# Two-layer block: pooling, sparse attention and memory branches, gated and merged

A Trainium2 kernel in Tile, and a series of changes to it. Each change is traced through the code, then its result is given.

The kernel runs `DEPTH` = 2 layers over 512 tokens of width 1024, with operands split into `hi` and `lo` F32R parts so that in most places three matmuls stand for one fp32 product. TensorE accumulates into eight PSUM banks under the tags `pj`, `at`, `tr` and `pv`; ScalarE and VectorE evacuate and split, and GpSimd works only on SBUF. Most weights arrive by DMA in `wraw` and are split into `whi` and `wlo`, and nearly all 2 KiB intermediates share the `s2` tag with `N_S2` = 52 slots. The `g1` gate and `az` projections use `quad`, a seven-product block scheme whose input sums come from `halves`. The tile framework derives semaphore waits from tile accesses, and `tc.issue_after` only adds issue order.

## The inputs

The reference program's inputs, by name, type and shape:

~~~text
x: float32 [1, 512, 1024]
mem: float32 [1, 256, 1024]
norm_g: float32 [2, 1024]
w_in: float32 [2, 1024, 7752]
pool_w: float32 [2, 4, 128, 128]
pool_scale: float32 [2, 512]
mem_norm_g: float32 [2, 1024]
w_mem_kv: float32 [2, 1024, 1024]
w_branch: float32 [2, 3, 512, 1024]
w_out: float32 [2, 1024, 1024]
rel_bias: float32 [32, 8]
final_g: float32 [1024]
~~~

## The kernel

This version passes the check below.

~~~python
from contextlib import ExitStack
import numpy as np
import concourse.bass as bass
import concourse.tile as tile
from concourse import mybir
from concourse.masks import make_identity
from concourse._compat import with_exitstack
F32 = mybir.dt.float32
F32R = mybir.dt.float32r
AF = mybir.ActivationFunctionType
ALU = mybir.AluOpType
AX = mybir.AxisListType
PSUM = bass.MemoryType.PSUM
DRAM = bass.MemoryType.DRAM
P = 128
D = 1024
S = 512
M = 256
DEPTH = 2
KT = D // P
H = 8
DH = 64
MH = 4
TOPK = 128
NQ = S // P
EPS = 1e-6
NEG = -1e30
TAKEN = -3e38
ATTN_SCALE = 64 ** -0.5
IDX_W_SCALE = (64 ** -0.5) * (8 ** -0.5)
MEM_SCALE = 128 ** -0.5
NREL = 640
C_PU, C_PZ, C_AQ, C_AK, C_AV, C_AZ = 0, 512, 1024, 1536, 2048, 2560
C_IQ, C_IK, C_MQ, C_MZ, C_G = 3072, 3584, 3656, 4168, 4680
TILED = (("iq", C_IQ, 4), ("mq", C_MQ, 4), ("pu", C_PU, 4), ("aq", C_AQ, 4), ("ak", C_AK, 4),
         ("mz", C_MZ, 4), ("pz", C_PZ, 4), ("g0", C_G, 8), ("g2", C_G + 2048, 8))
QUADS = (("az", C_AZ, 1), ("g1", C_G + 1024, 2))
TILE_AT = {}
_n = 0
for _name, _c, _k in TILED:
    TILE_AT[_name] = _n
    _n += _k
N_TILED = _n
QUAD_AT = {}
_n = 0
for _name, _c, _k in QUADS:
    QUAD_AT[_name] = _n
    _n += _k
G_NORM, G_MEM, G_POOL, G_FINAL = 0, 8, 16, 40
@with_exitstack
def kernel_body(
    ctx: ExitStack,
    tc: tile.TileContext,
    xT: bass.AP,
    memT: bass.AP,
    small: bass.AP,
    w_tiled: bass.AP,
    w_quad: bass.AP,
    w_idx: bass.AP,
    w_av: bass.AP,
    w_pool: bass.AP,
    w_mk: bass.AP,
    w_mv: bass.AP,
    w_br: bass.AP,
    w_out: bass.AP,
    rel_bias: bass.AP,
    onehot: bass.AP,
    out: bass.AP,
):
    nc = tc.nc
    V, A, G, T = nc.vector, nc.scalar, nc.gpsimd, nc.tensor
    cpool = ctx.enter_context(tc.tile_pool(name="cpool", bufs=1))
    keep = ctx.enter_context(tc.tile_pool(name="keep", bufs=1))
    wpool = ctx.enter_context(tc.tile_pool(name="wpool", bufs=3))
    work = ctx.enter_context(tc.tile_pool(name="work", bufs=2))
    dram = ctx.enter_context(tc.tile_pool(name="dram", bufs=1, space=DRAM))
    psum = ctx.enter_context(tc.tile_pool(name="psum", bufs=1, space=PSUM))
    count = [0]
    on_pe, on_pool, on_act, on_dve, on_sp = [], [], [], [], []
    def matmul(*a, **kw):
        on_pe[:] = [T.matmul(*a, **kw)]
    def behind_pe():
        return tc.issue_after(on_pe[0].ins)
    def nm(base):
        count[0] += 1
        return f"{base}_{count[0]}"
    N_S2 = 52
    SH1, PUMP1, PUMP2 = 0, 2, 9
    IQ_AT = (2, 3)
    MS = (2, 4, 5)
    def s2(base, dt=F32, shape=(P, S)):
        return work.tile(list(shape), dt, tag="s2", name=nm(base), bufs=N_S2)
    def wide(base):
        return work.tile([P, 1280], F32, tag="wide", name=nm(base), bufs=3)
    def small_tile(base, shape, dt=F32, bufs=6):
        return work.tile(list(shape), dt, tag=base, name=nm(base), bufs=bufs)
    PSUM_BUFS = {"pj": 3, "at": 2, "tr": 2, "pv": 1}
    def bank(tag, shape=(P, S)):
        return psum.tile(list(shape), F32, tag=tag, name=nm(tag), bufs=PSUM_BUFS[tag])
    def pj():
        return bank("pj")
    ident = cpool.tile([P, P], F32, tag="ident", name="ident")
    make_identity(nc, ident)
    ones = cpool.tile([P, 1], F32, tag="ones", name="ones")
    G.memset(ones, 1.0)
    mhalf = cpool.tile([P, 4], F32, tag="mhalf", name="mhalf")
    G.memset(mhalf, -0.5)
    warm = cpool.tile([P, 4], F32, tag="warm", name="warm")
    mask0 = cpool.tile([P, P], F32, tag="mask0", name="mask0")
    G.memset(mask0, 0.0)
    G.memset(mask0[0:64, 64:128], NEG)
    gains = cpool.tile([P, 48], F32, tag="gains", name="gains")
    edge = cpool.tile([P, 4, 16], F32, tag="edge", name="edge")
    for g in range(4):
        w = 2 << g
        for t in range(16):
            G.memset(edge[:, g, t:t + 1], float(np.float32(w) / np.float32(min(t + 1, w))))
    h_hi = [keep.tile([P, S], F32R, tag=f"hh{k}", name=f"hh{k}") for k in range(KT)]
    h_lo = [keep.tile([P, S], F32R, tag=f"hl{k}", name=f"hl{k}") for k in range(KT)]
    mem_row = cpool.tile([P, M], F32, tag="mem_row", name="mem_row")
    mem_col = cpool.tile([P, 4], F32, tag="mem_col", name="mem_col")
    pool_share = [0, 0]
    def sub_lo(out_lo, src, hi):
        pool_share[0] += pool_share[1]
        eng = V
        if pool_share[0] >= 4:
            pool_share[0] -= 4
            eng = G
        eng.tensor_sub(out_lo, src, hi)
    def split(hi, lo, src):
        A.copy(hi, src)
        return V.tensor_sub(lo, src, hi)
    def split_scaled(hi, lo, src, scale):
        on_act[:] = [A.mul(hi, src, scale)]
        return V.scalar_tensor_tensor(lo, src, scale, hi.bitcast(F32), op0=ALU.mult, op1=ALU.subtract)
    def chunk(src, n=1024, eng=None):
        return split_chunk(raw_chunk(src, n), n, eng)
    def raw_tile():
        return wpool.tile([P, 1024], F32, tag="wraw", name=nm("wraw"), bufs=5)
    def raw_chunk(src, n=1024):
        raw = raw_tile()
        nc.sync.dma_start(raw[:, :n], src)
        return raw
    def split_chunk(raw, n=1024, eng=None):
        hi = wpool.tile([P, 1024], F32R, tag="whi", name=nm("whi"), bufs=3)
        lo = wpool.tile([P, 1024], F32R, tag="wlo", name=nm("wlo"), bufs=3)
        A.copy(hi[:, :n], raw[:, :n])
        if eng is None:
            sub_lo(lo[:, :n], raw[:, :n], hi[:, :n])
        else:
            eng.tensor_sub(lo[:, :n], raw[:, :n], hi[:, :n])
        return hi, lo
    def mm3(ps, w_hi, w_lo, r_hi, r_lo, start, stop):
        matmul(ps, w_hi, r_hi, start=start, stop=False)
        matmul(ps, w_hi, r_lo, start=False, stop=False)
        matmul(ps, w_lo, r_hi, start=False, stop=stop)
    def mm3v(ps, t_hi, t_lo, w_hi, w_lo, start, stop):
        matmul(ps, t_hi, w_hi, start=start, stop=False)
        matmul(ps, t_hi, w_lo, start=False, stop=False)
        matmul(ps, t_lo, w_hi, start=False, stop=stop)
    def project(c, r_hi, r_lo, nk=KT, off=0, m=P, c0=0, n=S, out=None):
        hi, lo = c
        ps = pj() if out is None else out
        for k in range(nk):
            a = slice(off + k * m, off + k * m + m)
            mm3(ps[:m, :n], hi[:, a], lo[:, a], r_hi[k][:, c0:c0 + n], r_lo[k][:, c0:c0 + n],
                k == 0, k == nk - 1)
        return ps
    def tiled(l, name, i, c0=0, n=S, out=None):
        return project(chunk(w_tiled[l, TILE_AT[name] + i]), h_hi, h_lo, c0=c0, n=n, out=out)
    HALF = S // 2
    def halves(x, hi, lo):
        ts = {n: [] for n in ("t1", "t2", "t3", "t4")}
        for kp in range(2):
            f = {n: s2("tf", shape=(P, 2, HALF)) for n in ts}
            for a in range(2):
                x1, x2 = x[2 * kp + a], x[2 * kp + a + 4]
                b11, b12, b21, b22 = x1[:, :HALF], x1[:, HALF:], x2[:, :HALF], x2[:, HALF:]
                t1, t2, t3, t4 = (f[n][:, a, :] for n in ("t1", "t2", "t3", "t4"))
                G.tensor_sub(t1, b12, b11)
                G.tensor_sub(t3, b22, b12)
                G.tensor_sub(t2, b22, t1)
                G.tensor_sub(t4, b21, t2)
            for n in ts:
                th = s2("th", F32R, (P, 2, HALF))
                tl = s2("tl", F32R, (P, 2, HALF))
                split(th, tl, f[n])
                ts[n] += [(th[:, a, :], tl[:, a, :]) for a in range(2)]
        for n, k0, c0 in (("b11", 0, 0), ("b21", 4, 0), ("b22", 4, HALF)):
            ts[n] = [(hi[k][:, c0:c0 + HALF], lo[k][:, c0:c0 + HALF]) for k in range(k0, k0 + 4)]
        return ts
    def quad(src, b):
        m = {}
        o = [None] * 4
        def product(ps, w, name, first):
            hi, lo = w
            for k in range(4):
                r_hi, r_lo = b[name][k]
                for a in range(2):
                    c = slice((4 * a + k) * P, (4 * a + k + 1) * P)
                    d = ps[:, a * HALF:(a + 1) * HALF]
                    for i, (x, y) in enumerate(((hi, r_hi), (hi, r_lo), (lo, r_hi))):
                        matmul(d, x[:, c], y, start=first and k == 0 and a == 0 and i == 0,
                               stop=k == 3 and i == 2, skip_group_check=True)
        def p1():
            m["11"] = raw_chunk(src[0])
            w = split_chunk(m["11"], eng=V)
            m["r1"] = pj()
            product(m["r1"], w, "b11", True)
            m["s1"] = s2("s1")
            A.copy(m["s1"], m["r1"])
        def p5():
            m["21"], m["22"] = raw_chunk(src[1]), raw_chunk(src[2])
            m["S1"] = raw_tile()
            G.tensor_add(m["S1"], m["21"], m["22"])
            w = split_chunk(m["S1"], eng=V)
            m["r2"] = pj()
            product(m["r2"], w, "t1", True)
            m["s5"] = s2("s5")
            V.tensor_add(m["s5"], m["r2"], m["s1"])
        def p6():
            G.tensor_sub(m["21"], m["11"], m["21"])
            G.tensor_sub(m["11"], m["S1"], m["11"])
            w = split_chunk(m["11"], eng=V)
            m["r3"] = pj()
            product(m["r3"], w, "t2", True)
            m["u2"] = s2("u2")
            V.tensor_add(m["u2"], m["r3"], m["s1"])
        def p2():
            m["12"] = raw_chunk(src[3])
            w = split_chunk(m["12"], eng=V)
            product(m["r1"], w, "b21", False)
            for a in range(2):
                o[a] = s2("c")
                A.copy(o[a][:, :HALF], m["r1"][:, a * HALF:(a + 1) * HALF])
        def p7():
            w = split_chunk(m["21"], eng=V)
            product(m["r3"], w, "t3", False)
            for a in range(2):
                c = slice(a * HALF, (a + 1) * HALF)
                o[2 + a] = s2("c")
                V.tensor_add(o[2 + a][:, HALF:], m["r3"][:, c], m["s5"][:, c])
        def p3():
            G.tensor_sub(m["12"], m["12"], m["11"])
            w = split_chunk(m["12"], eng=V)
            product(m["r2"], w, "b22", False)
            for a in range(2):
                c = slice(a * HALF, (a + 1) * HALF)
                V.tensor_add(o[a][:, HALF:], m["r2"][:, c], m["u2"][:, c])
        def p4():
            w = split_chunk(m["22"], eng=V)
            product(m["r3"], w, "t4", False)
            for a in range(2):
                c = slice(a * HALF, (a + 1) * HALF)
                V.tensor_add(o[2 + a][:, :HALF], m["r3"][:, c], m["s1"][:, c])
        return [p1, p5, p6, p2, p7, p3, p4], o
    def quad_now(src, b, between=()):
        steps, o = quad(src, b)
        between = list(between)
        for f in steps:
            f()
            if between:
                between.pop(0)()
        return o
    def square_sums(col, sq, nb, start, stop):
        for b in range(nb):
            matmul(col[:, b:b + 1], sq[:, b * P:(b + 1) * P], ones, start=start and b == 0, stop=stop,
                     skip_group_check=True)
    def rstd_cols(col, nb, r):
        v = small_tile("rs_v", [P, 4])
        V.tensor_scalar(v[:, :nb], col[:, :nb], 1.0 / D, EPS, op0=ALU.mult, op1=ALU.add)
        on_pool[:] = [G.tensor_tensor(r[:, :nb], v[:, :nb], mhalf[:, :nb], op=ALU.pow)]
    def spread(r, nb):
        pb = bank("at")
        for b in range(nb):
            matmul(pb[:, b * P:(b + 1) * P], r[:, b:b + 1].to_broadcast([P, P]), ident,
                     start=True, stop=True)
        return pb
    def norm_add(sums, k, xk, n=S, apart=KT - 1):
        sq = s2("sq")[:, :n]
        on_act[:] = [A.activation(sq, xk, AF.Square)]
        last = on_act[0]
        if k not in (0, apart):
            last = V.tensor_add(sums[0], sums[0], sq)
        else:
            sums.append(sq)
        return last
    def norm_cols(sums, nb=NQ):
        col = bank("tr")
        for i, sq in enumerate(sums):
            square_sums(col, sq, nb, i == 0, i == len(sums) - 1)
        r = small_tile("rs_r", [P, 4])
        rstd_cols(col, nb, r)
        return r
    hfs = []
    def norm_x(l, x, pb):
        hfs.clear()
        for k in range(KT):
            hf = s2("hf")
            g = 20 * l + G_NORM + k
            V.scalar_tensor_tensor(hf, x[k], gains[:, g:g + 1], pb, op0=ALU.mult, op1=ALU.mult)
            A.copy(h_hi[k], hf)
            V.tensor_sub(h_lo[k], hf, h_hi[k])
            hfs.append(hf)
    def load_mem(ks=range(0, KT, 2)):
        ms = []
        for k in ks:
            t = s2("mem", shape=(P, 2, M))
            on_sp[:] = [nc.sync.dma_start(t, memT[k * P:(k + 2) * P, :].rearrange("(a p) m -> p a m", p=P))]
            ms.append(t)
        return ms
    def mem_parts(l, m, k):
        hi = s2("memh", F32R, (P, 2, M))
        lo = s2("meml", F32R, (P, 2, M))
        for a in range(2):
            g = 20 * l + G_MEM + k + a
            on_dve[:] = [split_scaled(hi[:, a, :], lo[:, a, :], m[:, a, :], gains[:, g:g + 1])]
        return [hi[:, 0, :], hi[:, 1, :]], [lo[:, 0, :], lo[:, 1, :]]
    def parts(base):
        return (work.tile([P, 1408], F32R, tag="pth", name=nm(base + "h"), bufs=2),
                work.tile([P, 1408], F32R, tag="ptl", name=nm(base + "l"), bufs=2))
    def next_mem(l):
        mh, ml = [], []
        for k in range(0, KT, 4):
            m = wide("mem")[:, :4 * M].rearrange("p (a m) -> p a m", m=M)
            nc.sync.dma_start(m, memT[k * P:(k + 4) * P, :].rearrange("(a p) m -> p a m", p=P))
            hi, lo = parts("mem")
            for a in range(4):
                c = slice(a * M, a * M + M)
                g = 20 * l + G_MEM + k + a
                split_scaled(hi[:, c], lo[:, c], m[:, a, :], gains[:, g:g + 1])
                mh.append(hi[:, c])
                ml.append(lo[:, c])
        return mh, ml
    def mem_k(l, h, mh, ml, c, banks):
        if h % 2 == 0:
            banks.append(pj())
        project(c, mh, ml, n=M, out=banks[-1][:, h % 2 * M:h % 2 * M + M])
    def mem_k_norm(banks):
        fs = []
        for ps in banks:
            fs.append(s2("mkf", shape=(P, 2, M)))
            V.tensor_mul(fs[-1], ps.rearrange("p (a m) -> p a m", a=2),
                         mem_row[:, None, :].to_broadcast([P, 2, M]))
        return fs
    def mem_k_end(fs):
        mk = []
        for f in fs:
            hi = s2("mkh", F32R, (P, 2, M))
            lo = s2("mkl", F32R, (P, 2, M))
            split(hi, lo, f)
            mk += [(hi[:, 0, :], lo[:, 0, :]), (hi[:, 1, :], lo[:, 1, :])]
        return mk
    def mem_v(l, c, b, mh, ml, part, pv):
        hi, lo = part
        for a in range(2):
            k = 2 * c + a
            w = slice(a * 512, a * 512 + 512)
            tk = slice(b * P, b * P + P)
            mm3v(pv[b], mh[k][:, tk], ml[k][:, tk], hi[:, w], lo[:, w], k == 0, k == KT - 1)
    def mem_v_end(pv):
        mv = []
        for b in range(2):
            hi = s2("mvh", F32R)
            lo = s2("mvl", F32R)
            split_scaled(hi, lo, pv[b], mem_col[:, b:b + 1])
            mv.append((hi, lo))
        return mv
    nc.scalar.dma_start(gains, small)
    A.activation(warm, mhalf, AF.Square)
    raw = raw_tile()
    hi, lo = (wpool.tile([P, 1024], F32R, tag=g, name=nm(g), bufs=3) for g in ("whi", "wlo"))
    mem0, mh, ml = [], [], []
    for i in range(2):
        c = slice(i * 512, (i + 1) * 512)
        mem0 += load_mem((4 * i,))
        nc.sync.dma_start(raw[:, c], w_mk[0, 0, :, c])
        mem0 += load_mem((4 * i + 2,))
        for k in (4 * i, 4 * i + 2):
            a, b = mem_parts(0, mem0[k // 2], k)
            mh += a
            ml += b
            if k == 4 * i:
                A.copy(hi[:, c], raw[:, c])
                V.tensor_sub(lo[:, c], raw[:, c], hi[:, c])
    first = [(hi, lo)]
    with tc.issue_after(on_sp[0].ins), tc.issue_after(on_act[0].ins), tc.issue_after(on_dve[0].ins):
        first += [chunk(w_mk[0, 1], eng=V)]
    sq = []
    for k in range(0, KT, 2):
        sq.append(s2("sq", shape=(P, 2, M)))
        G.tensor_mul(sq[-1], mem0[k // 2], mem0[k // 2])
        if k > 0:
            G.tensor_add(sq[0], sq[0], sq[-1])
    x = [s2("x") for _ in range(KT)]
    def load_x(*ks):
        for k in ks:
            last = nc.sync.dma_start(x[k], xT[k * P:(k + 1) * P, :])
        return tc.issue_after(last.ins)
    sums = []
    with load_x(0, 1):
        first.append(chunk(w_mk[0, 2], eng=V))
        behind = load_x(2, 3, 4)
    for k in range(3):
        norm_add(sums, k, x[k])
    with behind, tc.issue_after(on_act[0].ins):
        first.append(chunk(w_mk[0, 3], eng=V))
        behind = load_x(5, 6, 7)
    for k in range(3, 7):
        last = norm_add(sums, k, x[k])
    norm_add(sums, 7, x[7])
    banks, pv = [], [pj(), bank("pv")]
    mem_k(0, 0, mh, ml, first[0], banks)
    for h in (1, 2):
        with behind_pe():
            mem_k(0, h, mh, ml, first[h], banks)
    with behind_pe():
        col = bank("tr")
        for a in range(2):
            square_sums(col, sq[0][:, a, :], 2, a == 0, a == 1)
    with behind, tc.issue_after(last.ins), tc.issue_after(on_act[0].ins):
        rstd_cols(col, 2, mem_col)
        parts_v = [chunk(w_mv[0, c], eng=V) for c in range(2)]
    with behind_pe():
        mem_k(0, 3, mh, ml, first[3], banks)
    with behind_pe():
        r = norm_cols(sums)
    with behind_pe():
        mem_v(0, 0, 0, mh, ml, parts_v[0], pv)
    with behind_pe():
        pb = spread(r, NQ)
    with behind_pe():
        V.tensor_copy(mem_row, spread(mem_col, 2)[:, :M])
    with behind_pe():
        mem_v(0, 0, 1, mh, ml, parts_v[0], pv)
    mkf = mem_k_norm(banks)
    with tc.issue_after(on_pool[0].ins):
        parts_v += [chunk(w_mv[0, c], eng=G) for c in (2, 3)]
    with behind_pe():
        for c in range(1, 4):
            for b in range(2):
                mem_v(0, c, b, mh, ml, parts_v[c], pv)
    norm_x(0, x, pb)
    mk = mem_k_end(mkf)
    mv = mem_v_end(pv)
    bias_one = dram.tile([H, NREL], F32, name="bias_one")
    bias_row = dram.tile([H, P, NREL], F32, name="bias_row")
    x1 = dram.tile([D, S], F32, name="x1")
    def bias_heads():
        oh = wide("oh")[:32, :NREL]
        br = wide("br")[:H, :NREL]
        rb = small_tile("rb", [32, H], bufs=1)
        nc.sync.dma_start(oh, onehot)
        nc.sync.dma_start(rb, rel_bias)
        for i in range(2):
            c = slice(i * 320, (i + 1) * 320)
            ps = bank("at")
            matmul(ps[:H, :320], rb, oh[:, c], start=True, stop=True)
            A.copy(br[:, c], ps[:H, :320])
        nc.sync.dma_start(bias_one, br)
    def bias_rows():
        for h in range(H):
            nc.sync.dma_start(bias_row[h], bass.AP(tensor=bias_one.tensor, offset=bias_one.offset + h * NREL,
                                                   ap=[[0, P], [1, NREL]]))
    def rel_tile(h):
        e = s2("rel")
        nc.sync.dma_start(e, bass.AP(tensor=bias_row.tensor, offset=bias_row.offset + h * P * NREL + 127,
                                     ap=[[NREL - 1, P], [1, 512]]))
        return e
    background = []
    def pump(n, behind):
        n = min(n, len(background))
        if n:
            with tc.issue_after(behind.ins):
                for _ in range(n):
                    background.pop(0)()
    for l in range(DEPTH):
        pool_share[1] = 1
        ps = project(chunk(w_idx[l], 8 * 72, eng=G), h_hi, h_lo, m=72)
        ik_hi = s2("ikh", F32R)
        ik_lo = s2("ikl", F32R)
        for o in (0, 64):
            A.copy(ik_hi[o:o + 64, :], ps[0:64, :])
            V.tensor_sub(ik_lo[o:o + 64, :], ps[0:64, :], ik_hi[0:64, :])
        iw_row = s2("iwr")
        A.mul(iw_row[0:8, :], ps[64:72, :], IDX_W_SCALE)
        iw = small_tile("iw", [P, 3, 8], bufs=2)
        pt = bank("tr")
        for b in range(3):
            T.transpose(pt[:, b * 8:b * 8 + 8], iw_row[0:8, (b + 1) * P:(b + 2) * P], ident[0:8, 0:8])
        V.tensor_copy(iw.rearrange("p a b -> p (a b)"), pt[:, :24])
        def stack_pair(ps, n, scale=None):
            out2 = []
            for e in range(2):
                t = s2("stk", F32R)
                a, b = slice(64 * e, 64 * e + 64), slice(64 - 64 * e, 128 - 64 * e)
                if scale is None:
                    A.copy(t[a, :n], ps[a, :n])
                    V.tensor_sub(t[b, :n], ps[a, :n], t[a, :n])
                else:
                    A.mul(t[a, :n], ps[a, :n], scale)
                    V.scalar_tensor_tensor(t[b, :n], ps[a, :n], scale, t[a, :n].bitcast(F32),
                                           op0=ALU.mult, op1=ALU.subtract)
                out2.append(t)
            return out2
        iq = []
        for i in range(4):
            iq += stack_pair(tiled(l, "iq", i, c0=P, n=S - P, out=bank("at") if i in IQ_AT else None), S - P)
        vt = []
        pv = [pj(), pj(), pj(), bank("pv")]
        def values(c, i, part):
            hi, lo = part
            b, a = divmod(i, 2)
            k = 2 * c + a
            w = slice(a * 512, a * 512 + 512)
            tk = slice(b * P, b * P + P)
            mm3v(pv[b], h_hi[k][:, tk], h_lo[k][:, tk], hi[:, w], lo[:, w], k == 0, k == KT - 1)
        score = {}
        def index_score(qb, h):
            n = (qb + 1) * P
            if h == 0:
                score[qb] = s2("acc")
            acc = score[qb][:, :n]
            ps = bank("at")
            q = iq[h][:, (qb - 1) * P:qb * P]
            matmul(ps[:, :n], q, ik_hi[:, :n], start=True, stop=False)
            matmul(ps[:, :n], q, ik_lo[:, :n], start=False, stop=True)
            r = s2("relu")
            A.activation(r[:, :n], ps[:, :n], AF.Relu)
            w = iw[:, qb - 1, h:h + 1]
            if h == 0:
                V.tensor_scalar(acc, r[:, :n], w, None, op0=ALU.mult)
            else:
                V.scalar_tensor_tensor(acc, r[:, :n], w, acc, op0=ALU.mult, op1=ALU.add)
            if h == 7:
                G.memset(acc[0:64, n - 64:n], NEG)
        part = chunk(w_av[l, 0])
        for i in range(8):
            values(0, i, part)
        if l == 0:
            bias_heads()
        for qb in range(1, NQ):
            part = chunk(w_av[l, qb])
            for h in range(8):
                index_score(qb, h)
                values(qb, h, part)
        for b in range(NQ):
            t2 = []
            for g in range(2):
                t = s2("v", F32R, (P, 4, P))
                src = pv[b][:, g * 256:(g + 1) * 256].rearrange("p (h d) -> p h d", d=DH)
                A.copy(t[:, :, 0:64], src)
                V.tensor_sub(t[:, :, 64:128], src, t[:, :, 0:64])
                t2.append(t)
            vt.append(t2)
        hb = halves(hfs, h_hi, h_lo)
        def topk_round(qb, r):
            n = (qb + 1) * P
            a = score[qb]
            m8 = small_tile("m8", [P, 8])
            V.max(m8, a[:, :n])
            V.match_replace(out=a[:, :n], in_to_replace=m8, in_values=a[:, :n], imm_value=TAKEN)
        def mask_of(qb):
            n = (qb + 1) * P
            a = score[qb]
            V.tensor_scalar(a[:, :n], a[:, :n], TAKEN, NEG, op0=ALU.not_equal, op1=ALU.mult)
            G.memset(a[0:64, n - 64:n], NEG)
        for r in range(TOPK // 8):
            for qb in (1, 2, 3):
                background.append(lambda qb=qb, r=r: topk_round(qb, r))
        for qb in (1, 2, 3):
            background.append(lambda qb=qb: mask_of(qb))
        def to_keys(col_of, kb, qbs, col0, hi, lo):
            pt = bank("tr")
            for i, qb in enumerate(qbs):
                T.transpose(pt[:, i * P:(i + 1) * P], col_of(qb, kb), ident)
            n = len(qbs) * P
            A.copy(hi[:, col0:col0 + n], pt[:, :n])
            V.tensor_sub(lo[:, col0:col0 + n], pt[:, :n], hi[:, col0:col0 + n])
        y, yh, yl = {}, {}, {}
        mqs, pms, mps = {}, {}, {}
        def mq_tile(h):
            hi = s2("mqh", F32R)
            lo = s2("mql", F32R)
            mqs[h] = hi, lo
            return split(hi, lo, tiled(l, "mq", h, out=bank("at") if h == 0 else None))
        def mem_soft(h):
            mq_hi, mq_lo = mqs.pop(h)
            st = small_tile("mst", [P, 4, 4], bufs=4)
            pms[h] = []
            for g in range(2):
                ps = bank("at")
                for a in range(2):
                    tk = slice((2 * g + a) * P, (2 * g + a + 1) * P)
                    o = ps[:, a * M:(a + 1) * M]
                    matmul(o, mq_hi[:, tk], mk[h][0], start=True, stop=False)
                    matmul(o, mq_hi[:, tk], mk[h][1], start=False, stop=False)
                    matmul(o, mq_lo[:, tk], mk[h][0], start=False, stop=True)
                V.tensor_reduce(st[:, 0, 2 * g:2 * g + 2], ps.rearrange("p (a m) -> p a m", a=2),
                                op=ALU.max, axis=AX.X)
                V.tensor_scalar(st[:, 1, 2 * g:2 * g + 2], st[:, 0, 2 * g:2 * g + 2], -MEM_SCALE, None,
                                op0=ALU.mult)
                pp = s2("pm")
                for a in range(2):
                    i = 2 * g + a
                    A.activation(pp[:, a * M:(a + 1) * M], ps[:, a * M:(a + 1) * M], AF.Exp,
                                 bias=st[:, 1, i:i + 1], scale=MEM_SCALE, accum_out=st[:, 2, i:i + 1])
                V.reciprocal(st[:, 3, 2 * g:2 * g + 2], st[:, 2, 2 * g:2 * g + 2])
                for a in range(2):
                    i = 2 * g + a
                    V.tensor_scalar(pp[:, a * M:(a + 1) * M], pp[:, a * M:(a + 1) * M],
                                    st[:, 3, i:i + 1], None, op0=ALU.mult)
                    pms[h].append(pp[:, a * M:(a + 1) * M])
        def mem_turn(h):
            pm = pms.pop(h)
            hi, lo = parts("pm")
            for mb in range(2):
                to_keys(lambda qb, kb: pm[qb][:, kb * P:(kb + 1) * P], mb, range(NQ), mb * S, hi, lo)
            mps[h] = hi, lo
        def mem_mix(h):
            hi, lo = mps.pop(h)
            ps = bank("pv")
            for mb in range(2):
                w = slice(h * P, h * P + P)
                c = slice(mb * S, mb * S + S)
                mm3(ps, mv[mb][0][:, w], mv[mb][1][:, w], hi[:, c], lo[:, c], mb == 0, mb == 1)
            t = s2("ym")
            A.copy(t, ps)
            y["m", h] = t
        pw = s2("pw", shape=(P, 4, P))
        nc.sync.dma_start(pw, w_pool[l].rearrange("p (g d) -> p g d", g=4))
        pw_hi = s2("pwh", F32R, (P, 4, P))
        pw_lo = s2("pwl", F32R, (P, 4, P))
        A.copy(pw_hi, pw)
        G.tensor_sub(pw_lo, pw, pw_hi)
        pools, pls = {}, {}
        def pool_tile(g):
            ps = tiled(l, "pu", g)
            u = wide("pu")
            G.memset(u[:, 0:16], 0.0)
            A.copy(u[:, 16:16 + S], ps)
            uw = s2("uw")
            A.mul(uw, ps, float(2 << g))
            cur = u
            step = 1
            for i in range(g + 1):
                nxt = wide("ps")
                if i < g:
                    G.memset(nxt[:, 0:16], 0.0)
                G.tensor_add(nxt[:, 16:16 + S], cur[:, 16:16 + S], cur[:, 16 - step:16 + S - step])
                cur = nxt
                step *= 2
            G.tensor_mul(cur[:, 16:32], cur[:, 16:32], edge[:, g, :])
            d = s2("pd")
            G.tensor_sub(d, cur[:, 16:16 + S], uw)
            pools[g] = d
        def pool_split(g):
            hi = s2("plh", F32R)
            lo = s2("pll", F32R)
            pls[g] = hi, lo
            split_scaled(hi, lo, pools.pop(g), 1.0 / (2 << g))
        def pool_mix(g):
            hi, lo = pls.pop(g)
            ps = bank("pv")
            mm3(ps, pw_hi[:, g, :], pw_lo[:, g, :], hi, lo, True, True)
            t = s2("yp")
            A.mul(t, ps, gains[:, 20 * l + G_POOL + g:20 * l + G_POOL + g + 1])
            y["p", g] = t
        def z_tile(b, i, ps=None):
            if ps is None:
                ps = tiled(l, b + "z", i)
            t = s2("z")
            A.activation(t, ps, AF.Tanh, scale=0.5)
            V.scalar_tensor_tensor(t, t, 1.0, ps, op0=ALU.add, op1=ALU.mult)
            V.tensor_mul(t, t, y.pop((b, i)))
            yh[b, i] = s2("yh", F32R)
            yl[b, i] = s2("yl", F32R)
            return split_scaled(yh[b, i], yl[b, i], t, 0.5)
        acc, gate = {}, {}
        mg_hi, mg_lo = {}, {}
        def gate_tile(bi, j):
            ps = tiled(l, f"g{bi}", j)
            s = s2("sg")
            A.activation(s, ps, AF.Tanh, scale=0.5)
            gate[bi, j] = s
        def branch_tile(bi, jp):
            b = "pam"[bi]
            c = chunk(w_br[l, bi, jp])
            for a in range(2):
                j = 2 * jp + a
                s = gate.pop((bi, j))
                ps = project(c, [yh[b, i] for i in range(4)], [yl[b, i] for i in range(4)], nk=4, off=a * 512)
                last = V.scalar_tensor_tensor(s, s, 1.0, ps, op0=ALU.add, op1=ALU.mult)
                if j not in acc:
                    acc[j] = s
                else:
                    G.tensor_add(acc[j], acc[j], s)
            return last
        def merge(j):
            mg_hi[j] = s2("mgh", F32R)
            mg_lo[j] = s2("mgl", F32R)
            split_scaled(mg_hi[j], mg_lo[j], acc[j], 0.5)
        def branch_units(bi):
            out = []
            for jp in range(4):
                out += [lambda j=2 * jp + a: gate_tile(bi, j) for a in range(2)]
                out.append(lambda jp=jp: branch_tile(bi, jp))
            return out
        qs, khs, kls = {}, {}, {}
        def q_pair(i):
            qs[2 * i], qs[2 * i + 1] = stack_pair(tiled(l, "aq", i), S, ATTN_SCALE)
        def k_pair(i):
            ps = tiled(l, "ak", i)
            for e in range(2):
                kh = s2("kh", F32R)
                kl = s2("kl", F32R)
                a, b = slice(64 * e, 64 * e + 64), slice(64 - 64 * e, 128 - 64 * e)
                A.copy(kh[a, :], ps[a, :])
                A.copy(kh[b, :], ps[a, :])
                V.tensor_sub(kl[a, :], ps[a, :], kh[a, :])
                V.tensor_sub(kl[b, :], ps[a, :], kh[a, :])
                khs[2 * i + e], kls[2 * i + e] = kh, kl
        probs, pts = {}, {}
        Q_COL = (0, 128, 384, 768)
        def bias_of(h):
            rel = rel_tile(h)
            p = wide("p")
            for qb in range(NQ):
                n = (qb + 1) * P
                mb = mask0 if qb == 0 else score[qb]
                G.tensor_add(p[:, Q_COL[qb]:Q_COL[qb] + n], rel[:, 512 - n:512], mb[:, :n])
            probs[h] = p
        def soft(h, qbs):
            p = probs[h]
            st = small_tile("ast", [P, 3, 4], bufs=6)
            for qb in qbs:
                n = (qb + 1) * P
                nn = max(n, 256)
                ps = bank("at")
                q = qs[h][:, qb * P:(qb + 1) * P]
                matmul(ps[:, :nn], q, khs[h][:, :nn], start=True, stop=False)
                matmul(ps[:, :nn], q, kls[h][:, :nn], start=False, stop=True)
                pq = p[:, Q_COL[qb]:Q_COL[qb] + n]
                V.tensor_tensor_reduce(out=pq, in0=ps[:, :n], in1=pq, op0=ALU.add, op1=ALU.min,
                                       scale=-1.0, scalar=3e38, accum_out=st[:, 0, qb:qb + 1])
                A.activation(pq, pq, AF.Exp, bias=st[:, 0, qb:qb + 1], scale=-1.0,
                             accum_out=st[:, 1, qb:qb + 1])
                V.reciprocal(st[:, 2, qb:qb + 1], st[:, 1, qb:qb + 1])
                V.tensor_scalar(pq, pq, st[:, 2, qb:qb + 1], None, op0=ALU.mult)
        KEY_COL = (0, 512, 896, 1152)
        def turn(h, kbs):
            p = probs[h]
            if h not in pts:
                pts[h] = parts("pt")
                for t in pts[h]:
                    G.memset(t[:, 1152:1280].bitcast(F32), 0.0)
            hi, lo = pts[h]
            def col_of(qb, kb):
                c = Q_COL[qb] + kb * P
                return p[:, c:c + P]
            for kb in kbs:
                to_keys(col_of, kb, range(kb, NQ), (0, 512, 896, 1280)[kb], hi, lo)
        def mix(h):
            hi, lo = pts.pop(h)
            ps = bank("pv")
            e = h % 2
            for kb in range(NQ):
                q0 = min(kb, 2) * P
                w = vt[kb][h // 4][:, h % 4, :]
                for part in (hi, lo):
                    matmul(ps[:, q0:S], w, part[:, KEY_COL[kb]:KEY_COL[kb] + S - q0],
                             start=kb == 0 and part is hi, stop=kb == NQ - 1 and part is lo)
            if e == 0:
                y["a", h // 2] = s2("ya")
            t = s2("yt")
            a, b = slice(64 * e, 64 * e + 64), slice(64 - 64 * e, 128 - 64 * e)
            A.copy(t[a, :], ps[b, :])
            V.tensor_add(y["a", h // 2][a, :], ps[a, :], t[a, :])
        pool_share[1] = SH1
        units, after = [], {}
        for i in range(4):
            units += [lambda i=i: mq_tile(i), lambda i=i: pool_tile(3 - i)]
            for n, f in ((MS[0], lambda i=i: mem_soft(i)), (MS[1], lambda i=i: mem_turn(i)), (MS[2], lambda i=i: mem_mix(i)),
                         (4, lambda i=i: pool_split(3 - i)), (6, lambda i=i: pool_mix(3 - i))):
                after.setdefault(2 * i + n, []).append(f)
        units += [lambda b=b, i=i: z_tile(b, 3 - i if b == "p" else i) for b in "mp" for i in range(4)]
        for n, u in enumerate(units):
            for f in after.get(n, ()):
                f()
            last = u()
            if last:
                pump(PUMP1, last)
        if l == 0:
            bias_rows()
        for f in branch_units(0):
            last = f()
            if last:
                pump(PUMP2, last)
        q_pair(0)
        k_pair(0)
        while background:
            background.pop(0)()
        bias_of(0)
        pool_share[1] = 0
        fill = branch_units(2)
        def filler(i, pair):
            if i % 2 == 0 and i < 6:
                pair(i // 2 + 1)
            elif fill:
                fill.pop(0)()
        for i in range(H + 1):
            if i < H:
                soft(i, (0, 1))
                if i + 1 < H:
                    bias_of(i + 1)
            filler(i, q_pair)
            if i < H:
                soft(i, (2, 3))
            if i > 1:
                mix(i - 2)
            if i > 0:
                turn(i - 1, (0, 1))
            filler(i, k_pair)
            if i > 0:
                turn(i - 1, (2, 3))
        filler(H + 1, None)
        mix(H - 1)
        while fill:
            fill.pop(0)()
        between = [lambda i=i, c=c: z_tile("a", i, c)
                   for i, c in enumerate(quad_now(w_quad[l, QUAD_AT["az"]], hb))]
        for q in range(2):
            if q == 1 and l + 1 < DEPTH:
                mh, ml = next_mem(l + 1)
            for i, c in enumerate(quad_now(w_quad[l, QUAD_AT["g1"] + q], hb, between)):
                A.activation(c, c, AF.Tanh, scale=0.5)
                gate[1, 4 * q + i] = c
            between = ()
            for jp in (2 * q, 2 * q + 1):
                branch_tile(1, jp)
                for a in range(2):
                    merge(2 * jp + a)
        x = []
        sums, first = [], []
        src = xT if l == 0 else x1
        for j in range(KT):
            x.append(s2("x"))
            nc.sync.dma_start(x[j], src[j * P:(j + 1) * P, :])
        mg = [mg_hi[k] for k in range(KT)], [mg_lo[k] for k in range(KT)]
        if l + 1 < DEPTH:
            for j in range(KT):
                ps = project(chunk(w_out[l, j]), *mg)
                V.tensor_add(x[j], x[j], ps)
                nc.scalar.dma_start(x1[j * P:(j + 1) * P, :], x[j])
                norm_add(sums, j, x[j], apart=None)
            banks = []
            mem_k(l + 1, 0, mh, ml, chunk(w_mk[l + 1, 0], eng=G), banks)
            c1, c2 = (chunk(w_mk[l + 1, h], eng=G) for h in (1, 2))
            with behind_pe():
                r = norm_cols(sums)
            with behind_pe():
                mem_k(l + 1, 1, mh, ml, c1, banks)
            with behind_pe():
                pb = spread(r, NQ)
            norm_x(l + 1, x, pb)
            mem_k(l + 1, 2, mh, ml, c2, banks)
            mem_k(l + 1, 3, mh, ml, chunk(w_mk[l + 1, 3], eng=G), banks)
            mk = mem_k_end(mem_k_norm(banks))
            pv = [pj(), bank("pv")]
            for c in range(4):
                part = chunk(w_mv[l + 1, c], eng=G)
                for b in range(2):
                    mem_v(l + 1, c, b, mh, ml, part, pv)
            mv = mem_v_end(pv)
    sums = {0: [], 1: []}
    def last_tile(j, c, halves):
        c0, n = halves[0] * 256, len(halves) * 256
        ps = project(c, *mg, c0=c0, n=n)
        xj = x[j][:, c0:c0 + n]
        V.tensor_add(xj, xj, ps[:, :n])
        for i in halves:
            norm_add(sums[i], counts[i], x[j][:, i * 256:i * 256 + 256], 256)
            counts[i] += 1
        A.mul(xj, xj, gains[:, G_FINAL + j:G_FINAL + j + 1])
    def finish(half, r):
        c = slice(half * 256, half * 256 + 256)
        pb = spread(r, 2)
        if half == 0:
            pbs = s2("pbs")
            A.copy(pbs[:, :256], pb[:, :256])
        for k in (0, 2, 6, 4):
            o = s2("o", shape=(P, 2, 256))
            for a in range(2):
                if k == 6 and half == 0:
                    G.tensor_mul(o[:, a, :], x[k + a][:, c], pbs[:, :256])
                else:
                    V.tensor_mul(o[:, a, :], x[k + a][:, c], pb[:, :256])
            nc.sync.dma_start(out[k * P:(k + 2) * P, c].rearrange("(a p) t -> p a t", p=P), o)
    counts = [0, 0]
    for j in range(KT - 3):
        last_tile(j, chunk(w_out[l, j]), (0, 1))
    tail = [(j, chunk(w_out[l, j])) for j in range(KT - 3, KT)]
    for j, c in tail:
        last_tile(j, c, (0,))
    last_tile(*tail[2], (1,))
    r = norm_cols(sums[0], 2)
    last_tile(*tail[1], (1,))
    finish(0, r)
    last_tile(*tail[0], (1,))
    finish(1, norm_cols(sums[1], 2))
def _bucket_onehot():
    rel = np.arange(NREL) - 511
    n = np.abs(rel)
    large = 8 + (np.log(np.maximum(n, 1).astype(np.float32) / np.float32(8)) / np.float32(np.log(128.0))
                 * np.float32(8)).astype(np.int32)
    b = np.where(rel > 0, 16, 0) + np.where(n < 8, n, np.minimum(large, 15))
    return (np.arange(32)[:, None] == b[None, :]).astype(np.float32)
def kernel(x, mem, norm_g, w_in, pool_w, pool_scale, mem_norm_g, w_mem_kv, w_branch, w_out, rel_bias,
           final_g):
    import concourse.bacc as bacc
    from concourse.bass_utils import run_bass_kernel_spmd
    def arr(a):
        return np.ascontiguousarray(np.asarray(a))
    x, mem, norm_g, w_in, pool_w, pool_scale, mem_norm_g, w_mem_kv, w_branch, w_out, rel_bias, final_g = (
        np.asarray(a) for a in (x, mem, norm_g, w_in, pool_w, pool_scale, mem_norm_g, w_mem_kv, w_branch,
                                w_out, rel_bias, final_g))
    L = DEPTH
    def cols(w, c, n, k):
        t = w[:, :, c:c + n * P].reshape(L, k, P, n, P).transpose(0, 3, 2, 1, 4)
        return t.reshape(L, n, P, k * P)
    def quads(w, c, n, k):
        t = w[:, :, c:c + n * 4 * P].reshape(L, 2, k // 2, P, n, 2, 2, P)
        t = t.transpose(0, 4, 5, 1, 3, 6, 2, 7)
        t = np.stack([t[:, :, a, b] for a, b in ((0, 0), (1, 0), (1, 1), (0, 1))], axis=2)
        return t.reshape(L, n, 4, P, k * P)
    def rows(w):
        return w.reshape(L, 4, 2, P, 512).transpose(0, 1, 3, 2, 4).reshape(L, 4, P, 1024)
    def per_part(g):
        return g.reshape(-1, P).T
    arrays = {
        "xT": arr(x[0].T),
        "memT": arr(mem[0].T),
        "small": arr(np.concatenate(
            [per_part(g) for l in range(L) for g in (norm_g[l], mem_norm_g[l], pool_scale[l])]
            + [per_part(final_g)], axis=1)),
        "w_tiled": arr(np.concatenate([cols(w_in, c, n, KT) for _, c, n in TILED], axis=1)),
        "w_quad": arr(np.concatenate([quads(w_in, c, n, KT) for _, c, n in QUADS], axis=1)),
        "w_idx": arr(w_in[:, :, C_IK:C_IK + 72].reshape(L, KT, P, 72).transpose(0, 2, 1, 3).reshape(L, P, KT * 72)),
        "w_av": arr(rows(w_in[:, :, C_AV:C_AV + 512])),
        "w_pool": arr(pool_w.transpose(0, 2, 1, 3).reshape(L, P, 512)),
        "w_mk": arr(cols(w_mem_kv, 0, 4, KT)),
        "w_mv": arr(rows(w_mem_kv[:, :, 512:])),
        "w_br": arr(w_branch.reshape(L, 3, 4, P, 4, 2, P).transpose(0, 1, 4, 3, 5, 2, 6).reshape(L, 3, 4, P, 1024)),
        "w_out": arr(cols(w_out, 0, 8, KT)),
        "rel_bias": arr(rel_bias),
        "onehot": _bucket_onehot(),
    }
    nc = bacc.Bacc("TRN2", target_bir_lowering=False, num_devices=1, dynamic_dma_scratch_size=1024)
    args = [nc.dram_tensor(f"in_{n}", a.shape, mybir.dt.from_np(a.dtype), kind="ExternalInput").ap()
            for n, a in arrays.items()]
    out = nc.dram_tensor("out_T", (D, S), F32, kind="ExternalOutput").ap()
    with tile.TileContext(nc) as tc:
        kernel_body(tc, *args, out)
    r = run_bass_kernel_spmd(nc, [{f"in_{n}": a for n, a in arrays.items()}], core_ids=[0])
    return np.ascontiguousarray(r.results[0]["out_T"].T)[None]
~~~

## The check

Each version is built for the chip and then run in the instruction-level simulator with its race detector on. The run must end, and the outputs must be finite and agree with the reference within bounds. A version can fail by a data race (a PSUM bank conflict among them), a semaphore race, a deadlock, NaN or inf, wrong values, a read of memory that it has not written, or a refusal by the build. The simulator fills memory that was never written with NaN and refuses most reads of bytes that still belong to an earlier tile. Tile gives a tile its slot at its first write; tiles of one tag take their slots in the order in which the code first writes them, while other ready work may be reordered; a deadlock over slots is found when the kernel is built.

## Change 1, to the kernel above

~~~diff
--- before.py
+++ after.py
@@ -577,6 +577,9 @@
             n = len(qbs) * P
             A.copy(hi[:, col0:col0 + n], pt[:, :n])
             V.tensor_sub(lo[:, col0:col0 + n], pt[:, :n], hi[:, col0:col0 + n])
+        def parts(base):
+            return (work.tile([P, 1408], F32R, tag="pth", name=nm(base + "h"), bufs=2),
+                    work.tile([P, 1408], F32R, tag="ptl", name=nm(base + "l"), bufs=2))
         y, yh, yl = {}, {}, {}
         mqs, pms, mps = {}, {}, {}
         def mq_tile(h):
@@ -827,15 +830,18 @@
         mix(H - 1)
         while fill:
             fill.pop(0)()
-        between = [lambda i=i, c=c: z_tile("a", i, c)
-                   for i, c in enumerate(quad_now(w_quad[l, QUAD_AT["az"]], hb))]
+        for i, c in enumerate(quad_now(w_quad[l, QUAD_AT["az"]], hb)):
+            z_tile("a", i, c)
+        if l + 1 < DEPTH:
+            mh, ml = [], []
+            for i, m in enumerate(load_mem()):
+                a, b = mem_parts(l + 1, m, 2 * i)
+                mh += a
+                ml += b
         for q in range(2):
-            if q == 1 and l + 1 < DEPTH:
-                mh, ml = next_mem(l + 1)
-            for i, c in enumerate(quad_now(w_quad[l, QUAD_AT["g1"] + q], hb, between)):
+            for i, c in enumerate(quad_now(w_quad[l, QUAD_AT["g1"] + q], hb)):
                 A.activation(c, c, AF.Tanh, scale=0.5)
                 gate[1, 4 * q + i] = c
-            between = ()
             for jp in (2 * q, 2 * q + 1):
                 branch_tile(1, jp)
                 for a in range(2):
~~~

The change loads the next layer's memory with `load_mem` and `mem_parts` before the `g1` quads in place of `next_mem`, runs the `z_tile` calls after the whole `az` quad, and defines `parts` again inside the layer loop. Two things are to be checked: whether the `s2` tiles live across the `g1` quads fit in 52 slots, and whether `mh` and `ml` keep the tile order and gains that `mem_k` expects.

After `mix(H - 1)` and the last `fill` unit, the `s2` tiles with readers left are 16 `th`/`tl` tiles of `hb`, 8 in `acc` and 4 in `y`: 28. The `az` quad adds `s1`, `s5`, `u2` and four `c`, making 35. Each `z_tile` takes `t`, `yh`, `yl` and ends `t`, `c` and one `y`, leaving 16 + 8 + 8 = 32. Memory leaves eight `memh`/`meml`, so 40, and the first `g1` quad peaks at 47. Its gates end in `branch_tile`; `merge` turns four `acc` into eight `mgh`/`mgl`, giving 44. Seven more make 51 even if no `th`/`tl` is released. After the quads the output projection holds 16 `mgh`/`mgl`, 8 memory, 8 `x` and 2 `sq` tiles, 34. First writes follow code order, so 52 slots serve all.

`load_mem` puts row tile `k + a` of `memT` into slice `a`. With `k` = `2 * i`, `mem_parts` scales it by gains column `20 * (l + 1) + 8 + 2 * i + a`, and both lists grow in order 0 to 7. `project` reads `r_hi[k]` and `mem_v` reads `mh[k]` with `k = 2 * c + a`, the same numbering. The second `parts` repeats the same tags, shapes and `bufs`.

Verdict: it passes the check.

Result: the version passed the check.

## Change 2, on top of change 1

~~~diff
--- before.py
+++ after.py
@@ -56,6 +56,7 @@
     small: bass.AP,
     w_tiled: bass.AP,
     w_quad: bass.AP,
+    w_out4: bass.AP,
     w_idx: bass.AP,
     w_av: bass.AP,
     w_pool: bass.AP,
@@ -84,7 +85,7 @@
     def nm(base):
         count[0] += 1
         return f"{base}_{count[0]}"
-    N_S2 = 52
+    N_S2 = 54
     SH1, PUMP1, PUMP2 = 0, 2, 9
     IQ_AT = (2, 3)
     MS = (2, 4, 5)
@@ -169,7 +170,7 @@
     def tiled(l, name, i, c0=0, n=S, out=None):
         return project(chunk(w_tiled[l, TILE_AT[name] + i]), h_hi, h_lo, c0=c0, n=n, out=out)
     HALF = S // 2
-    def halves(x, hi, lo):
+    def halves(x, hi, lo, scale=None):
         ts = {n: [] for n in ("t1", "t2", "t3", "t4")}
         for kp in range(2):
             f = {n: s2("tf", shape=(P, 2, HALF)) for n in ts}
@@ -184,7 +185,10 @@
             for n in ts:
                 th = s2("th", F32R, (P, 2, HALF))
                 tl = s2("tl", F32R, (P, 2, HALF))
-                split(th, tl, f[n])
+                if scale is None:
+                    split(th, tl, f[n])
+                else:
+                    split_scaled(th, tl, f[n], scale)
                 ts[n] += [(th[:, a, :], tl[:, a, :]) for a in range(2)]
         for n, k0, c0 in (("b11", 0, 0), ("b21", 4, 0), ("b22", 4, HALF)):
             ts[n] = [(hi[k][:, c0:c0 + HALF], lo[k][:, c0:c0 + HALF]) for k in range(k0, k0 + 4)]
@@ -217,7 +221,7 @@
             m["r2"] = pj()
             product(m["r2"], w, "t1", True)
             m["s5"] = s2("s5")
-            V.tensor_add(m["s5"], m["r2"], m["s1"])
+            A.copy(m["s5"], m["r2"])
         def p6():
             G.tensor_sub(m["21"], m["11"], m["21"])
             G.tensor_sub(m["11"], m["S1"], m["11"])
@@ -226,6 +230,7 @@
             product(m["r3"], w, "t2", True)
             m["u2"] = s2("u2")
             V.tensor_add(m["u2"], m["r3"], m["s1"])
+            G.tensor_add(m["s5"], m["s5"], m["s1"])
         def p2():
             m["12"] = raw_chunk(src[3])
             w = split_chunk(m["12"], eng=V)
@@ -254,13 +259,10 @@
                 c = slice(a * HALF, (a + 1) * HALF)
                 V.tensor_add(o[2 + a][:, :HALF], m["r3"][:, c], m["s1"][:, c])
         return [p1, p5, p6, p2, p7, p3, p4], o
-    def quad_now(src, b, between=()):
+    def quad_now(src, b):
         steps, o = quad(src, b)
-        between = list(between)
         for f in steps:
             f()
-            if between:
-                between.pop(0)()
         return o
     def square_sums(col, sq, nb, start, stop):
         for b in range(nb):
@@ -316,22 +318,6 @@
             g = 20 * l + G_MEM + k + a
             on_dve[:] = [split_scaled(hi[:, a, :], lo[:, a, :], m[:, a, :], gains[:, g:g + 1])]
         return [hi[:, 0, :], hi[:, 1, :]], [lo[:, 0, :], lo[:, 1, :]]
-    def parts(base):
-        return (work.tile([P, 1408], F32R, tag="pth", name=nm(base + "h"), bufs=2),
-                work.tile([P, 1408], F32R, tag="ptl", name=nm(base + "l"), bufs=2))
-    def next_mem(l):
-        mh, ml = [], []
-        for k in range(0, KT, 4):
-            m = wide("mem")[:, :4 * M].rearrange("p (a m) -> p a m", m=M)
-            nc.sync.dma_start(m, memT[k * P:(k + 4) * P, :].rearrange("(a p) m -> p a m", p=P))
-            hi, lo = parts("mem")
-            for a in range(4):
-                c = slice(a * M, a * M + M)
-                g = 20 * l + G_MEM + k + a
-                split_scaled(hi[:, c], lo[:, c], m[:, a, :], gains[:, g:g + 1])
-                mh.append(hi[:, c])
-                ml.append(lo[:, c])
-        return mh, ml
     def mem_k(l, h, mh, ml, c, banks):
         if h % 2 == 0:
             banks.append(pj())
@@ -854,9 +840,12 @@
             nc.sync.dma_start(x[j], src[j * P:(j + 1) * P, :])
         mg = [mg_hi[k] for k in range(KT)], [mg_lo[k] for k in range(KT)]
         if l + 1 < DEPTH:
+            mb = halves([acc[k] for k in range(KT)], *mg, scale=0.5)
+            cs = []
             for j in range(KT):
-                ps = project(chunk(w_out[l, j]), *mg)
-                V.tensor_add(x[j], x[j], ps)
+                if j % 4 == 0:
+                    cs = quad_now(w_out4[l, j // 4], mb)
+                V.tensor_add(x[j], x[j], cs[j % 4])
                 nc.scalar.dma_start(x1[j * P:(j + 1) * P, :], x[j])
                 norm_add(sums, j, x[j], apart=None)
             banks = []
@@ -951,6 +940,7 @@
             + [per_part(final_g)], axis=1)),
         "w_tiled": arr(np.concatenate([cols(w_in, c, n, KT) for _, c, n in TILED], axis=1)),
         "w_quad": arr(np.concatenate([quads(w_in, c, n, KT) for _, c, n in QUADS], axis=1)),
+        "w_out4": arr(quads(w_out, 0, 2, KT)),
         "w_idx": arr(w_in[:, :, C_IK:C_IK + 72].reshape(L, KT, P, 72).transpose(0, 2, 1, 3).reshape(L, P, KT * 72)),
         "w_av": arr(rows(w_in[:, :, C_AV:C_AV + 512])),
         "w_pool": arr(pool_w.transpose(0, 2, 1, 3).reshape(L, P, 512)),
~~~

The change computes the first layer's output projection with `quad_now` on a new `w_out4`, splits the `s5` sum between two engines, raises `N_S2` to 54 and removes `next_mem`, the outer `parts` and the `between` argument. Two things are to be checked: whether all pools fit in SBUF with 54 `s2` slots, and whether the `s2` tiles live together during the `w_out4` products fit in those slots.

Each tag of `work` occupies `bufs` times its largest tile. Per partition, `s2` is 54 × 2048 B = 108 KiB, `wide` 3 × 5120 B = 15 KiB, `pth` and `ptl` 4 × 5632 B = 22 KiB, and the `small_tile` tags, padded to 32 B, 1440 B: 146.4 KiB. Opened before it, `keep` holds 16 × 2 KiB = 32 KiB, `wpool` 11 × 4 KiB = 44 KiB and `cpool` about 2.6 KiB. The Trainium skill's page "SBUF — State Buffer" gives 224 KiB of active memory, which leaves 145.4 KiB before `dynamic_dma_scratch_size=1024` is taken off. Removing the outer `parts` saves nothing, because the inner one uses the same tags.

During the first `w_out4` quad, 16 `mgh`/`mgl`, 8 memory, 8 `x` and 16 `th`/`tl` tiles are live, 48, and the quad's seven make 55 in code order. The 55th, `o[3]`, closes no circle: the `p3` adds that end `u2` need nothing from it.

Slots are handed out only inside a pool that has been placed. `work` exceeds the remaining SBUF by about 1 KiB even with no scratch, so it cannot be placed.

Verdict: the build refuses it.

Result: the version was refused by the build.

~~~text
ValueError: Not enough space for pool "work" with 146.40625 kb per partition, max_allocated=0 in MemoryType.SB. There was 144.28125 kb per partition left
  Pool allocated at kernel.py:76
  line 959, in kernel: kernel_body(tc, *args, out)
~~~

## Change 3, to the kernel above

~~~diff
--- before.py
+++ after.py
@@ -217,7 +217,7 @@
             m["r2"] = pj()
             product(m["r2"], w, "t1", True)
             m["s5"] = s2("s5")
-            V.tensor_add(m["s5"], m["r2"], m["s1"])
+            A.copy(m["s5"], m["r2"])
         def p6():
             G.tensor_sub(m["21"], m["11"], m["21"])
             G.tensor_sub(m["11"], m["S1"], m["11"])
@@ -226,6 +226,7 @@
             product(m["r3"], w, "t2", True)
             m["u2"] = s2("u2")
             V.tensor_add(m["u2"], m["r3"], m["s1"])
+            G.tensor_add(m["s5"], m["s5"], m["s1"])
         def p2():
             m["12"] = raw_chunk(src[3])
             w = split_chunk(m["12"], eng=V)
~~~

The change fills `s5` in `p5` by a ScalarE copy of `r2` and adds `s1` to it on GpSimd at the end of `p6`, where one VectorE add did both. Two things are to be checked: whether the copy reads `r2` before the `b22` product in `p3` accumulates onto that bank, and whether `p7` reads `s5` only after the GpSimd add has completed.

`p5` issues the `t1` product into bank `r2` and then `A.copy(m["s5"], m["r2"])`; the next writer of that bank is the `b22` product in `p3`. All are accesses of one tile, so the copy waits for the `t1` matmuls and the `b22` matmuls wait for the copy. `b22` is called with `first` False, so its matmuls add to the sum standing in all 512 columns, which the copy has left untouched.

`G.tensor_add(m["s5"], m["s5"], m["s1"])` reads two ScalarE results, `s5` from `p5` and `s1` from `p1`, and waits for both. All its operands lie in SBUF; the PSUM read stays on ScalarE. The two `p7` adds on VectorE read columns 0:256 and 256:512 of `s5` and wait for this add. The Trainium skill's "GPSIMD Engine Reference" says an instruction completes when the writes of all eight cores have drained, so that wait covers the data.

The copy keeps fp32 values and the add has the same two terms. `s5` is still first written between `s1` and `u2` and last read in `p7`, so the `s2` count is unchanged.

Verdict: it passes the check.

Result: the version passed the check.
